# A change to a kernel

A Trainium2 kernel in raw Bass. Each change is traced through the code before it is run; then its result is given, and at the end why.

## The inputs

From the reference program:

~~~python
D_MODEL = 1024
BATCH = 1
SEQ = 1024
DEPTH = 1
D_MIX = 2 * D_MODEL
D_CONV = D_MIX // 2
D_LRU = D_MIX - D_CONV
CONV_GROUPS = 8
LRU_HEADS = 8
LRU_HEAD_DIM = D_LRU // LRU_HEADS
CONV_KERNEL = 31
SHORT_CONV = 4
LRU_C = 8.0
D_IN = 3 * D_CONV + 2 * D_LRU
EPS = 1e-6
GRID_W = 64
CTX_LEN = 256
N_MIXERS = 2
M_HEADS = 4
M_DV = D_MODEL // M_HEADS
M_DK = M_DV // 2
M_CHUNK = 128
M_PROJ = 2 * M_HEADS * M_DK + 2 * M_HEADS * M_DV + 4 * M_HEADS
F_GROUPS = 8
F_GROUP_DIM = D_MODEL // F_GROUPS
FFN_DIM = 2816
CONV_W = 3
_drawn_inputs = setup_inputs
def setup_inputs(seed=0):
    out = dict(first_inputs(seed))
    for name, value in second_inputs(seed + 1).items():
        if name != "x":
            out[name + "_2"] = value
    return out
def setup_inputs(seed=0):
    import zlib
    import numpy as np
    out = dict(_drawn_inputs(seed))
    spreads = {}
    factors = {'dw_b': 3.961,
     'cln_b': 6.651,
     'pw2_b': 3.675,
     'br': 8.0,
     'bi': 5.924,
     'ffn_conv_b_2': 7.823}
    for name, (base, spread) in spreads.items():
        noise = np.random.default_rng([zlib.crc32(name.encode()), seed]).standard_normal(out[name].shape)
        drawn = base * np.exp(spread * noise) if base else spread * noise
        out[name] = __import__('jax').numpy.asarray(drawn.astype(out[name].dtype))
    for name, factor in factors.items():
        out[name] = (out[name] * factor).astype(out[name].dtype)
    return out
~~~

## The kernel

This version passes the check below. Parts that the changes do not touch are left out, as marked.

~~~python
from contextlib import ExitStack
import concourse.bass as bass
from concourse import mybir
F32 = mybir.dt.float32
F32R = mybir.dt.float32r
ALU = mybir.AluOpType
ACT = mybir.ActivationFunctionType
ds = bass.ds
P = 128
EPS = 1e-6
BIG = 1e30
GRID = 64
def block_pair_kernel(nc, A, out):
    x, ctx = A["x"][0], A["ctx_2"][0]
    SEQ, D = x.shape
    CTX = ctx.shape[0]
    KD = D // P
    NT = SEQ // P
    NC = CTX // P
    TAPS = A["dw_w"].shape[1]
    SHORT = A["sc_w"].shape[1]
    FFN = A["ffn_down_w_2"].shape[1]
# ... lines 23 to 27 left out
    MP = A["m_in_w_2"].shape[2]
# ... lines 29 to 33 left out
    mod_w, w_in, pw2_w, w_out = A["mod_w"][0], A["w_in"][0], A["pw2_w"][0], A["w_out"][0]
    ada_w, m_in_w, m_out_w = A["ada_w_2"][0], A["m_in_w_2"][0], A["m_out_w_2"][0]
    up_w, down_w = A["ffn_up_w_2"][0], A["ffn_down_w_2"][0]
# ... lines 37 to 51 left out
    def place(name, src, n):
# ... lines 53 to 55 left out
        stage_rows.append((fill[0] // P, fill[0] % P, n, src))
# ... lines 57 to 59 left out
    for name in ("norm_g", "mod_b", "dw_b", "cln_g", "cln_b", "pw2_b", "sc_b", "br", "bi", "lam"):
        place(name, vec(A[name][0]), A[name].shape[1] // P)
    place("c", vec(A["c"][0]), KD)
    place("sc_w", A["sc_w"][0].rearrange("t (k p) -> (t k) p", p=P), SHORT * KD)
    for name in ("pre_mix_g_2", "post_mix_g_2", "pre_ffn_g_2", "post_ffn_g_2", "m_norm_g_2", "ffn_conv_b_2", "ada_b_2"):
        place(name, vec(A[name][0]), A[name].shape[1] // P)
    place("c_2", vec(A["c_2"][0]), KD)
    place("final_g", vec(A["final_g"]), KD)
    dw = A["dw_w"][0].rearrange("t (k p) -> (t k) p", p=P)
# ... lines 69 to 71 left out
    place("ffn_conv_w", A["ffn_conv_w_2"][0].rearrange("t (k p) -> (t k) p", p=P), 3 * KF)
    place("m_in_b", vec(A["m_in_b_2"][0][0:GATE_ROW]), GATE_ROW // P)
    place("gate_b", vec(A["m_in_b_2"][0][MP - P:MP]), 1)
    place("c_ctx", vec(A["c_ctx_2"]), KD)
    NST = (fill[0] + P - 1) // P
    with ExitStack() as ctxs:
        def sb(name, shape, dt=F32):
            return ctxs.enter_context(nc.sbuf_tensor(name, shape, dt))
        def sem(name):
            return ctxs.enter_context(nc.semaphore(name))
        sems = {}
        shared = {}
        def share(total, *events):
            at_count = 0
            for name, n in events:
                shared[name] = (total, at_count)
                at_count += n
# ... lines 89 to 95 stand in the diff
                        ("xT_sb", "hs_ok", NT)):
            share(f"{a}_then_{b}", (a, n), (b, 0))
        share("act_rows", ("side_tmp", (SIDE - 1) * (KD - 1)), ("ln_sq", KD), ("sq_ok", KD), ("ysq_ok", 2 * KD), ("zsq_ok", 2 * KD))
        share("dve_rows", ("side_read", KD - 1), ("ln_sub", KD), ("ln_sum", KD - 1), ("ln_t", KD), ("yconv_ok", KD), ("x1_ok", KD),
              ("x2n", KD), ("x2_sb", KD), *((f"{n}{h}", KD) for h in range(2) for n in ("x3_sb", "h2_t")))
        for n in range(4):
            share(f"tile_in{n}", (f"mod_in{n}", 32), (f"ada_in{n}", 16 * KD if n < 3 else 0), (f"late_in{n}", 16 * KD), (f"act_in{n}", 0))
        for s in range(2):
            share(f"cs_tile_in{s}", (f"mod_in{4 + s}", 32), (f"cs_in{s}", 0))
            share(f"res_tile_in{s}", (f"mod_in{6 + s}", 32), (f"res_in{s}", 0))
        for n, name in enumerate(("g_in", "g_high", "g_low")):
            share(f"x_in{n}_then_v_out{n}", (f"x_in{n}", 16), (name, KD * (32 if n == 0 else 1)), (f"v_out{n}", 0))
# ... lines 108 to 113 stand in the diff
            if name not in sems:
                sems[name] = sem(name)
            return sems[name]
        BEGIN_AT_ONE = ("cs_free0", "cs_free1", "res_free0", "res_free1", "msum_ok", "xs_ok",
                        "lru_y", "v_ok", "cs_out", "proj_out0", "proj_out1", "h_out0", "h_out1",
                        "ffn_conv", "ffn_silu", "act_sb",
                        "cs_sb", "p_ok", "num_free", "act_out", "bx", "h_sb0", "h_sb1")
        def at(name, n):
            return ev(name), n + (1 if name in BEGIN_AT_ONE else shared.get(name, (name, 0))[1])
        with nc.sbuf_tensor("mod_tiles", [P, 2 * KD, SEQ], F32) as mod_t:
            pass
        XH = sb("XH", [P, KD, SEQ], F32R)
        XL = sb("XL", [P, KD, SEQ], F32R)
        with nc.sbuf_tensor("ctx_memory", [P, 4 * SEQ], F32) as ctx_mem:
            pass
        XCH = sb("XCH", [P, KD, CTX], F32R)
        XCL = sb("XCL", [P, KD, CTX], F32R)
        raw = [sb(f"raw{s}", [P, KD, P]) for s in range(2)]
        wh = [sb(f"wh{s}", [P, KD, P], F32R) for s in range(2)]
        wl = [sb(f"wl{s}", [P, KD, P], F32R) for s in range(2)]
        B1 = sb("B1", [P, KD, SEQ])
        with nc.sbuf_tensor("combined_tokens", [P, 4, KD // 2, SEQ // 2], F32R) as CT:
            pass
        B2 = sb("B2", [P, KD, SEQ])
        VP = SEQ + 32
        LP = SEQ + 4
        SCR = sb("SCR", [P, VP + LP + 5 * SEQ])
        PV = sb("PV", [P, NST * P])
        NJ = TAPS + SHORT + 6
        PJ = sb("PJ", [P, KD, NJ])
        ident = sb("ident", [P, P])
        avg = sb("avg", [P, P])
        mask = [sb(f"mask{d}", [P, P]) for d in range(2)]
        CA = sb("CA", [P, KD, 4])
        MOD = sb("MOD", [P, 3 * KD])
        ADA = sb("ADA", [P, 6 * KD, 2])
        SC = sb("SC", [P, 9, KD])
# ... lines 151 to 156 stand in the diff
        PJd = sb("PJd", [P, NJ])
        PJa = sb("PJa", [P, NJ])
        lam4 = sb("lam4", [P, 4, KD])
        BD = sb("BD", [P, KD // 2])
        US = sb("US", [P, SEQ // 2])
        rec_t = [sb(f"rec{d}", [P, HEADS]) for d in range(2)]
        PSA = ctxs.enter_context(nc.psum_tensor("PS", [P, 4 * SEQ], F32))
        PS = [PSA[:, SEQ * b:SEQ * (b + 1)] for b in range(4)]
        lxpad = SCR[:, VP:VP + LP]
        T = [SCR[:, 0:SEQ], SCR[:, VP:VP + SEQ]] + [SCR[:, VP + LP + SEQ * n:VP + LP + SEQ * (n + 1)] for n in range(5)]
# ... lines 167 to 174 left out
        side_t = [b2[:, n * D:(n + 1) * D] for n in range(3)] + [T[5]] + [b2[:, n * D:(n + 1) * D] for n in range(3)]
        gate_acc = ctx_mem[:, SEQ:2 * SEQ]
        def early_sums(n):
            return n if n <= KD else 2 * n - KD
        side_tmp = (T[4], T[2])
        late_acc = b1[:, 2 * ALL:2 * ALL + LATE * D]
        lru_out = [b2[:, n * D:(n + 1) * D] for n in (4, 5, 0, 1, 2)] + [T[0], T[1], T[3]]
        sq_t = (T[2], T[3], T[4])
        xsH = XCH[:].rearrange("p k t -> p (k t)")[:, 0:SEQ]
# ... lines 184 to 189 stand in the diff
        xs_t, r_t, i_t, a_t, msum_t = T[2:7]
        kctx = b1[:, 2 * ALL:2 * ALL + HQ // P * CTX].rearrange("p (h t) -> p h t", t=CTX)
        ctx_t = SCR[:, VP + LP + 3 * SEQ:].rearrange("p (c d) -> p c d", c=NC)
        HALF = SEQ // 2
        ORDER = sorted(range(NT), key=lambda c: (max(c, NT - 1 - c), -c))
        def strips(t, n):
            return t[:, 2 * n:2 * n + 2, HALF:SEQ]
        def halves(t):
            return t.rearrange("p (a t) -> p a t", a=2)
        def by_block(t):
            return t.rearrange("p a (b t) -> p a b t", t=P)
        H = [strips(mod_t[:, 0:KD, :], n) for n in range(4)] + [halves(ctx_mem[:, SEQ * n:SEQ * (n + 1)]) for n in range(4)]
        H_GATE = [strips(mod_t[:, KD:2 * KD, :], n) for n in range(4)] + [strips(B1, n) for n in range(4)]
# ... lines 203 to 242 left out
        def pcol(name, k=0):
            return PV[:, ds(k + col[name], 1)]
        def pvec(name, n):
            return PV[:, col[name]:col[name] + n]
# ... lines 247 to 250 left out
        M = []
        for d, flat in enumerate((b1, b2)):
# ... lines 253 to 262 left out
            for slot, (buf, off) in enumerate(((SCR, d * n_loaded), (flat, second_slot))):
# ... lines 264 to 275 left out
        COLS = b1[:, M[0]["cols"]:M[0]["cols"] + NCH * NCOL].rearrange("p (c n) -> p c n", n=NCOL)
# ... lines 277 to 284 left out
        landed = [sem("landed0"), sem("landed1")]
        hi_done, lo_done, unit_used = sem("hi_done"), sem("lo_done"), sem("unit_used")
        taken = [sem("psum_taken0"), sem("psum_taken1")]
# ... lines 288 to 340 left out
        PAIRS, HK = KF - 2, KD // 2
# ... lines 342 to 349 left out
        class Chain:
            def __init__(self, eng, name):
                self.eng, self.sem, self.base, self.i, self.n, self.k = eng, ev(name), 0, 0, 0, 0
# ... lines 353 to 357 left out
            def sig(self, ins):
                self.k += 1
                ins.then_inc(self.sem, 1)
            def wait(self, back=0):
                self.eng.wait_ge(self.sem, self.i * self.n + (self.base + self.k - back))
            def link(self, ins):
                self.sig(ins)
                self.wait()
# ... lines 366 to 384 left out
            return ORDER.index(j if d == 0 else NT - 1 - j)
        def indices(k, slot, d):
            n, x = 2 * k + slot, 4 * k + (2 * slot + d)
            return n, x, n + -NC, x + -2 * NC
        block = ctxs.enter_context(nc.Block())
        @block.sync
        def _(sp):
            def unit(U, slot, src, kc=KD):
                sp.wait_ge(lo_done, U + 1)
                sp.dma_start(raw[slot][:, 0:kc, :], src).then_inc(landed[slot], 16)
# ... lines 395 to 400 stand in the diff
                if U < 2 * KD:
                    unit(U, U % 2, cols_of(w_in, 0, KD, (1 - U % 2) * D + P * (U // 2)))
                    return
                i = (U - 2 * KD) // 3
                part = {lx_unit(i): 3, ls_unit(i): 4, cs_unit(i): 2}[U]
                unit(U, U % 2, cols_of(w_in, 0, KD, part * D + P * i))
            def gate_weights(i):
                if i:
                    sp.wait_ge(*at("g_low", i))
                for c, name in enumerate(("wr", "wi")):
                    sp.dma_start(g_raw[:, c:c + 1, :], A[name][0][i:i + 1].rearrange("h d e -> d h e")).then_inc(ev("g_in"), 16)
# ... lines 412 to 417 left out
            for t in range(2 * KD):
                k, c = t % KD, (D, 0)[t // KD]
                sp.dma_start(mod_t[:, t, :], mod_w[P * k:P * (k + 1), c:c + D]).then_inc(ev(f"mod_in{t // 2}"), 16)
            l1_load(0)
            l1_load(1)
            for q in range(KD):
                sp.wait_ge(*at(f"mod_in{q}", 32))
# ... lines 425 to 427 left out
            sp.dma_start(ctxT_d.rearrange("(k p) t -> p k t", p=P),
                         SCR[:, VP:VP + 2 * SEQ].rearrange("p (k t) -> p k t", k=KD)).then_inc(ev("ctxT_out"), 16)
# ... lines 430 to 489 left out
            def proj_store(e, s):
                sp.wait_ge(*at("proj_sb", e + 1))
                row = e - 1 if e <= QK_TILES else e - 1 + KD
                dst, src = (gates_d, stage[s][P - 4 * HEADS:P, :]) if e == 0 else \
                    (qkvo_d[NC:NCH, :, row, :].rearrange("c p t -> p c t"), stage[s][:, CTX:ALL].rearrange("p (c t) -> p c t", t=P))
                sp.dma_start(dst, src).then_inc(ev(f"proj_out{s}"), 16)
            def v_store(p):
                blocks, half = V_PASSES[p]
                for i, c in enumerate(blocks):
# ... lines 499 to 516 left out
            W = ALL // 16
# ... lines 518 to 525 left out
            sp.dma_start(v_bias, A["m_in_b_2"][0][2 * HQ:2 * HQ + D].rearrange("(o n) -> o n", o=1).to_broadcast([P, D])).then_inc(ev("v_bias_in"), 16)
# ... lines 527 to 530 left out
            sp.dma_start(lf_d.rearrange("h (a w) -> (h a) w", w=W), LS[:, 0, :]).then_inc(ev("lf_out"), 16)
            sp.wait_ge(*at("lf_out", 16))
# ... lines 533 to 537 left out
            def rows_store():
                sp.wait_ge(*at("rows_sb", 1))
                for q, (f, b) in enumerate(zip(RQ, UN)):
                    for d, r in enumerate((f[0:HEADS, :], b[32:32 + HEADS, :])):
                        row = (2 * q + d) * HEADS
                        dst, src = (rows_d[row:row + HEADS, :], r) if q < 3 else \
                            (um_d[d][:, (q - 3) * HEADS:(q - 2) * HEADS, :].rearrange("c h t -> h c t"), r.rearrange("h (c t) -> h c t", t=P))
                        sp.dma_start(dst, src).then_inc(ev("rows_out"), 16)
# ... lines 546 to 614 left out
            for n, c in enumerate(ORDER):
# ... lines 616 to 650 left out
            for g, (k0, kc) in enumerate(down):
# ... lines 652 to 668 left out
            for n, c in enumerate(ORDER):
# ... lines 670 to 674 left out
        def _(pool):
            step = Chain(pool, "pool_step")
            tt = nc.gpsimd.tensor_tensor
            def low(U, slot, kc=KD):
                pool.wait_ge(hi_done, U + 1)
                tt(wl[slot][:, 0:kc, :], raw[slot][:, 0:kc, :], wh[slot][:, 0:kc, :].bitcast(F32), ALU.subtract).then_inc(lo_done, 1)
            pool.sem_inc(lo_done, 2)
            nc.gpsimd.memset(ident[:], 0.0).then_inc(step.sem, 1)
            nc.gpsimd.memset(avg[:], 1.0 / D).then_inc(step.sem, 1)
# ... lines 684 to 689 stand in the diff
            nc.gpsimd.affine_select(out=ident[:], in_=ident[:], compare_op=ALU.not_equal, fill=1.0, base=0,
                                    pattern=[[-1, P]], channel_multiplier=1).then_inc(ev("consts"), 1)
            nc.gpsimd.affine_select(out=mask[0][:], in_=mask[0][:], compare_op=ALU.is_ge, fill=BIG, base=0,
                                    pattern=[[1, P]], channel_multiplier=-1).then_inc(ev("consts"), 1)
            nc.gpsimd.affine_select(out=mask[1][:], in_=mask[1][:], compare_op=ALU.is_ge, fill=BIG, base=0,
                                    pattern=[[-1, P]], channel_multiplier=1).then_inc(ev("consts"), 1)
            low(0, 0)
            low(1, 1)
            pool.wait_ge(*at("xl_L1", KD))
# ... lines 699 to 879 left out
        def _(act):
# ... lines 881 to 903 left out
                if g.n // 2 > 2:
                    with act.Fori(1, g.n // 2 - 1) as i:
                        pair(i, False, (kc, kc))
                pair(g.n // 2 - 1, False, (kc, kc_next))
            for c in range(NT // 2):
                act.dma_start(B1[:, 2 * c:2 * c + 2, :], x[2 * P * c:2 * P * (c + 1), :].rearrange("(c p) d -> p c d", p=P)).then_inc(ev(f"x_in{c}"), 16)
            act.dma_start(ctx_t, ctx.rearrange("(c p) d -> p c d", p=P)).then_inc(ev("ctx_tok"), 16)
            act.wait_ge(*at("consts", 3))
            for c in range(NT + NC):
                if c < NT:
# ... lines 914 to 923 stand in the diff
            act.wait_ge(*at("diag", 1))
            for c in range(NC):
                step.sig(f(ctx_t[:, c, :], ctx_t[:, c, :], ACT.Copy, scale=small[:, 2, NT + c:NT + c + 1]))
            step.wait()
            act.sem_inc(ev("ctxn"), 1)
            act.wait_ge(*at("ctxT_ps", 1))
            for c in range(NC):
                step.sig(f(SCR[:, VP:VP + 2 * SEQ].rearrange("p (k t) -> p k t", k=KD)[:, :, c * P:(c + 1) * P],
                           PS[c][:].rearrange("p (k t) -> p k t", k=KD), ACT.Copy))
            step.wait()
# ... lines 934 to 996 left out
            def ls_evac(i):
# ... lines 998 to 1000 left out
                f(ls_t, PS[0][:], ACT.Silu).then_inc(ev("ls_sb"), 1)
# ... lines 1002 to 1006 left out
            def cs_evac(i):
# ... lines 1008 to 1011 left out
                f(cs_t, PS[b][:], ACT.Silu).then_inc(ev("cs_sb"), 1)
# ... lines 1013 to 1083 left out
            for t in range(KD - 1):
# ... lines 1085 to 1087 left out
                if t == KD - 3:
                    act.wait_ge(*at("var_ps", 1))
                    f(small[:, 1, 0:NT], PS[3][:, 0:NT], ACT.Sqrt, bias=eps[:]).then_inc(ev("ln_sd"), 1)
            for k in range(KD):
# ... lines 1092 to 1096 left out
                step.link(f(T[2 + k % 2], B1[:, k, :], ACT.Silu, scale=pcol("cln_g", k), bias=pcol("cln_b", k)))
# ... lines 1098 to 1122 left out
            for t in range(CX.n):
# ... lines 1124 to 1129 left out
                if t == 1:
                    act.wait_ge(*at("stat1_ps", 1))
# ... lines 1132 to 1174 left out
            def weights(k, slot, d, seq):
# ... lines 1176 to 1182 left out
                for h in range(HEADS):
                    ins = f(m["M"][:, h, :], m["M"][:, h, :], ACT.Exp, scale=-1.0, bias=gate_col(COLS, 0, n, d)[:, h:h + 1])
                ins.then_inc(ev("e_ok"), 1)
# ... lines 1186 to 1196 left out
            def read_ssq(n):
                act.wait_ge(*at("hs_ok", n + 1))
                for h in range(HEADS):
                    p = slice(h * DV, (h + 1) * DV)
                    ins = f(T[6][:, p], head(n, h), ACT.Square, accum_out=small[:, 3, HEADS * (n % 4) + h:HEADS * (n % 4) + h + 1])
                step.link(ins)
# ... lines 1203 to 1304 left out
            def tok_high(i, k):
# ... lines 1306 to 1311 left out
                if i in (2, 3):
                    ins = f(dst, t, ACT.Copy)
                else:
                    ins = f(dst, t, ACT.Identity, bias=ADA[:, 3 * KD + HK + k, 0:1] if i == 4 else BD[:, k:k + 1])
                ins.then_inc(ev("xt_hi"), 1)
# ... lines 1317 to 1326 left out
            def first_silu(p):
                act.wait_ge(*at("ffn_conv", p + 1))
                act.wait_ge(*at("act_sb", p))
                f(T[3], T[1], ACT.Silu).then_inc(ev("ffn_silu"), 1)
# ... lines 1331 to 1343 left out
            def gate_silu(s):
                act.wait_ge(*at("cv_ok", 2 * s + 2))
                act.wait_ge(*at("act_sb", s + 2))
                f(T[3], T[1], ACT.Silu).then_inc(ev("ffn_silu"), 1)
# ... lines 1348 to 1411 left out
            for g, (k0, kc) in enumerate(down):
# ... lines 1413 to 1437 left out
        def _(pe):
            mm = nc.tensor.matmul
            def product(ps, w, kc, X, n, ready=None, before=0, release=None):
# ... lines 1441 to 1443 left out
                for k in range(kc):
                    if ready:
                        pe.wait_ge(*at(ready, before + k + 1))
                    for W, Y in ((wh[w], XHt), (wl[w], XHt), (wh[w], XLt)):
                        for c in range(0, n, step_n):
                            last = mm(ps[:, c:c + step_n], W[:, k, :], Y[:, k, c:c + step_n], start=(seen == 0), stop=(seen == total - 1))
# ... lines 1450 to 1457 left out
            def opening(g, ready, ahead, between={}):
                for step_n in range(KD + ahead):
                    if step_n in between:
                        between[step_n]()
                    for s, k in ((0, step_n), (1, step_n - ahead)):
# ... lines 1463 to 1470 left out
                        for n, (W, Y) in enumerate(((wh[w], XH), (wl[w], XH), (wh[w], XL))):
                            for c in range(0, SEQ, 512):
                                last = mm(ps[:, c:c + 512], W[:, k, :], Y[:, k, c:c + 512], start=(k == 0 and n == 0), stop=(k == KD - 1 and n == 2))
# ... lines 1474 to 1492 left out
            def stat(ps, *srcs, event):
                for c in range(0, SEQ, 512):
                    for n, src in enumerate(srcs):
                        last = mm(ps[:, c:c + 512], avg[:], src[:, c:c + 512], start=(n == 0), stop=(n == len(srcs) - 1))
                last.then_inc(ev(event), 1)
            def token_sums(ps, *srcs, event):
                for c in range(NT):
                    for n, src in enumerate(srcs):
                        last = mm(ps[:, c:c + 1], src[:, P * c:P * (c + 1)], avg[:, 0:1], start=(n == 0), stop=(n == len(srcs) - 1))
# ... lines 1502 to 1506 left out
            pe.sem_inc(unit_used, 2)
            pe.sem_inc(taken[0], 1)
            pe.sem_inc(taken[1], 1)
            pe.wait_ge(*at("consts", 3))
            for c in range(NT):
                if c % 2 == 0:
                    pe.wait_ge(*at(f"x_in{c // 2}", 16))
                if c >= 2:
                    pe.wait_ge(*at("xT_sb", c - 1))
# ... lines 1516 to 1525 stand in the diff
            last.then_inc(ev("r_ps"), 1)
            pe.wait_ge(*at("ctxn", 1))
            pe.wait_ge(*at("xT_sb", NT))
            for c in range(NC):
# ... lines 1530 to 1541 stand in the diff
                    for c in range(KD):
                        mm(PS[2][:, 2 * EARLY * KD + c:2 * EARLY * KD + c + 1], gate_acc[:, c * P:(c + 1) * P], ones[:], start=True, stop=True)
                for c in range(KD):
                    for v in range(2):
                        last = mm(PS[2][:, 2 * (KD * h + c) + v:2 * (KD * h + c) + v + 1], ada_acc[h][v][:, c * P:(c + 1) * P], ones[:], start=True, stop=True)
                last.then_inc(ev("ada_used"), 1)
            def gates(i):
                pe.wait_ge(*at("g_low", i + 1))
                pe.wait_ge(*at("xsh", i + 1))
                b = 0 if i < KD - 1 else 1
# ... lines 1552 to 1556 left out
                for n, (W, Y) in enumerate(((g_wh, xsH), (g_wl, xsH), (g_wh, xsL))):
                    if n == 2:
                        pe.wait_ge(*at("xsl", i + 1))
                    for c, ps in enumerate((PS[2], PS[b])):
                        for h in range(0, SEQ, 512):
                            last = mm(ps[:, h:h + 512], W[:, c, :], Y[:, h:h + 512], start=(n == 0), stop=(n == 2))
# ... lines 1563 to 1579 left out
            def late_chunk_opening(g, ready):
                for s, k0, k1 in ((0, 0, KD - 1), (1, 0, KD - 3), (0, KD - 1, KD), (1, KD - 3, KD)):
# ... lines 1582 to 1585 left out
                    for k in range(k0, k1):
                        pe.wait_ge(*at(ready, k + 1))
                        for n, (W, Y) in enumerate(((wh[w], XH), (wl[w], XH), (wh[w], XL))):
                            for c in range(0, SEQ, 512):
                                last = mm(ps[:, c:c + 512], W[:, k, :], Y[:, k, c:c + 512], start=(k == 0 and n == 0), stop=(k == KD - 1 and n == 2))
# ... lines 1591 to 1593 left out
            for t in range(2, KD):
                if t == 3:
                    pe.wait_ge(*at("msum_ok", KD))
                    pe.wait_ge(*at("r_ok", KD))
                    stat(PS[2], msum_t, event="mean_ps")
                elif t == KD - 2:
                    pe.wait_ge(*at("ln_sum", KD - 1))
                    token_sums(PS[3], T[5], event="var_ps")
                elif t == KD - 1:
                    pe.wait_ge(*at("ln_diag", 1))
                    stat(PS[3], T[6], event="ln_r")
# ... lines 1605 to 1610 left out
            for t in range(CX.n):
                if t == 2:
# ... lines 1613 to 1615 left out
                    for c in range(NT):
                        mm(PS[2][:, 2 * c:2 * c + 2], T[3][:, P * c:P * (c + 1)], SC[:, 3, 0:2], start=True, stop=False)
                        for q, src in enumerate((T[4], T[6])):
                            last = mm(PS[2][:, 2 * c + q:2 * c + q + 1], src[:, P * c:P * (c + 1)], avg[:, 0:1], start=False, stop=q == 1)
                    last.then_inc(ev("stat1_ps"), 1)
# ... lines 1621 to 1623 left out
            stat(PS[3], T[6], event="n1_r2")
            pe.wait_ge(*at("n1_diag1", 1))
            stat(PS[2], T[3], event="n1_r1")
# ... lines 1627 to 1647 left out
            def v_pass(p, blocks):
                for u in range(4):
# ... lines 1650 to 1652 left out
                    for kk in range(V_STEP):
                        k = V_STEP * u + kk
                        for i, c in enumerate(blocks):
# ... lines 1656 to 1658 left out
                            for m, (X, W) in enumerate(((X_H, W_H), (X_H, W_L), (X_L, W_H))):
                                last = mm(v_bank(V_BLOCKS * p + i), X[:, k, t0:t0 + P], W[:, kk, :], start=(k == 0 and m == 0), stop=(k == KD - 1 and m == 2))
# ... lines 1661 to 1663 left out
            for p, (blocks, _) in enumerate(V_PASSES):
# ... lines 1665 to 1668 left out
            for c in range(LATE * KD):
                last = mm(LATE_PS[:, c:c + 1], late_acc[:, c * P:(c + 1) * P], ones[:], start=True, stop=True)
            last.then_inc(ev("late_ps"), 1)
            pe.wait_ge(*at("gate_rows_in", 16))
            for c in range(NCH):
                last = nc.tensor.transpose(PS[3][:, NCOL * c:NCOL * (c + 1)], ROWS[:, P * c:P * (c + 1)], ident[0:NCOL, 0:NCOL])
# ... lines 1675 to 1679 left out
            def scores(k, slot, d, seq):
# ... lines 1681 to 1686 left out
                if not is_final(x):
                    if x:
                        pe.wait_ge(*at("kw_ok", x))
                    for h in range(HEADS):
                        last = nc.tensor.transpose(KT[:, h * P:(h + 1) * P], m["k"][:, h, :], ident[:])
                    last.then_inc(ev("t_ps"), 1)
                if seq:
                    if y:
                        pe.wait_ge(*at("p_ok", y))
                    for h in range(HEADS):
                        last = mm(QK[:, h * P:(h + 1) * P], m["k"][:, h, :], m["q"][:, h, :], start=True, stop=True)
                    last.then_inc(ev("s_ps"), 1)
            def heads(k, slot, d, seq):
# ... lines 1700 to 1702 left out
                def outputs(h):
                    if y:
                        pe.wait_ge(*at("num_free", HEADS * (y - 1) + h + 1))
                    mm(num_bank(h), w["p"][:, h, :], m["va"][:, h, :], start=True, stop=False)
                    mm(num_bank(h), w["q2"][:, h, :], w["C"][:, h, :], start=False, stop=True).then_inc(ev("num_ps"), 1)
                def update(h):
# ... lines 1709 to 1713 left out
                    mm(DC[h % 2], w["kw"][:, h, :], m["va"][:, h, :], start=True, stop=True).then_inc(ev("dc_ps"), 1)
# ... lines 1715 to 1732 left out
            def read_transposes(n):
# ... lines 1734 to 1746 left out
                for k in range(KD):
                    last = nc.tensor.transpose(PS[b][:, k * P:(k + 1) * P], block_of(n, k), ident[:])
# ... lines 1749 to 1753 left out
            def piece(ps, w, X, k, c, n):
                for m, (W, Y) in enumerate(((wh[w], XH), (wl[w], XH), (wh[w], XL))):
                    last = mm(ps[:, c:c + n], W[:, k, :], Y[:, k, c:c + n], start=(k == 0 and m == 0), stop=(k == KD - 1 and m == 2))
# ... lines 1757 to 1777 left out
            def half_mean(ps, *srcs, event):
                for n, src in enumerate(srcs):
                    last = mm(part(ps, 1), avg[:], src, start=(n == 0), stop=(n == len(srcs) - 1))
                last.then_inc(ev(event), 1)
            def square_mean(h, k):
# ... lines 1783 to 1785 left out
                last = mm(part(PS[3], 1), avg[:], xsq_part(h, k), start=(k == 0), stop=(k == KD - 1))
                if k == KD - 1:
                    last.then_inc(ev(f"n3_ps{h}"), 1)
            def squares_at(t):
                at_chunk = {KD + 4: (1, 3, 5, 6, 7), KD + 5: (0, 1, 2)}.get(t, ())
                first = 0 if t == KD + 4 else 5
                return {c: (lambda k=first + n: square_mean(0, k)) for n, c in enumerate(at_chunk)}
# ... lines 1793 to 1832 left out
            def pair_product(s, i):
# ... lines 1834 to 1848 left out
                for k in range(HK):
                    for n, (W, Y) in enumerate(((W_H, X_H), (W_L, X_H), (W_H, X_L))):
                        ins = mm(bank, W[:, k, :], Y[:, k, :], start=(k == 0 and n == 0), stop=(k == HK - 1 and n == 2))
                ins.then_inc(ev("q_used"), 1)
# ... lines 1853 to 1856 left out
            for g, (k0, kc) in enumerate(down[:LAST]):
                group(G7[g], "xl_G7", k0, f"x_used_G7{g}", kc)
            def last_piece(t, k):
                h, w, b = t // KD, (G7[LAST].U + t) % 2, (G7[LAST].T + t) % 2
                for m, (W, Y) in enumerate(((wh[w], XH), (wl[w], XH), (wh[w], XL))):
                    c = HALF * h
                    last = mm(PS[b][:, c:c + HALF], W[:, k, :], Y[:, k, c:c + HALF], start=(k == 0 and m == 0), stop=(k == LAST_KC - 1 and m == 2))
# ... lines 1864 to 1874 left out
            def out_block(n, k):
                return nc.tensor.transpose(PS[OUT_BANK[n]][:, k * P:(k + 1) * P], B1[:, k, n * P:(n + 1) * P], ident[:])
# ... lines 1877 to 1903 left out
            for t in range(2, 2 * KD):
                if t == KD + 1:
                    pe.wait_ge(*at("zssq_ok", KD + 1))
                    half_mean(PS[2], part(T[0], 0), event="n4_ps0")
# ... lines 1908 to 1918 left out
            half_mean(PS[2], part(T[0], 1), part(T[3], 1), event="n4_ps1")
# ... lines 1920 to 1923 left out
        def _(dve):
            step = Chain(dve, "dve_step")
            V = nc.vector
            def log1p(e, s, z, p):
                step.link(V.tensor_scalar(s, e, 2.0, None, ALU.add))
                step.link(V.reciprocal(s, s))
                step.link(V.tensor_tensor(s, e, s, ALU.mult))
                step.link(V.tensor_tensor(z, s, s, ALU.mult))
                n = LOG1P_TERMS
                step.link(V.tensor_scalar(p, z, 1.0 / (2 * n + 1), 1.0 / (2 * n - 1), ALU.mult, ALU.add))
                for t in range(n - 2, -1, -1):
# ... lines 1935 to 1969 stand in the diff
            dve.sem_inc(ev("mod_ok"), 1)
            dve.wait_ge(*at("r_ps", 1))
            def h_low(k):
                dve.wait_ge(*at("xh_L1", k + 1))
                V.scalar_tensor_tensor(out=XL[:, k, :], in0=T[5 + k % 2], scalar=MOD[:, k:k + 1], in1=XH[:, k, :].bitcast(F32),
                                       op0=ALU.add, op1=ALU.subtract).then_inc(ev("xl_L1"), 1)
            dve.wait_ge(*at("ctxT_ps", 1))
            for k in range(KD):
                if k >= 2:
                    dve.wait_ge(*at("xl_L1", k - 1))
# ... lines 1980 to 1983 left out
            dve.wait_ge(*at("pv", 1))
# ... lines 1985 to 1995 left out
            for n, name in enumerate(("sc_b", "br", "bi")):
# ... lines 1997 to 1999 left out
            def short_conv(i):
# ... lines 2001 to 2008 left out
                n, acc = TAPS + 1, PS[2][:]
                step.link(V.tensor_scalar(acc, lxpad[:, 0:SEQ], PJ[:, i, n:n + 1], PJ[:, i, n + SHORT:n + SHORT + 1], ALU.mult, ALU.add))
                for t in range(1, SHORT):
                    ins = V.scalar_tensor_tensor(out=acc if t < SHORT - 1 else xs_t, in0=lxpad[:, t:t + SEQ], scalar=PJ[:, i, n + t:n + t + 1],
                                                 in1=acc, op0=ALU.mult, op1=ALU.add)
                    if t < SHORT - 1:
                        step.link(ins)
                ins.then_inc(ev("xs_ok"), 1)
            def conv_steps(first, end):
                for n in range(first, end):
                    j = min(n // STEPS, KD - 1)
                    back = n - j * STEPS
                    v, acc = B1[:, j, :], PS[3]
# ... lines 2022 to 2024 left out
                    if back == 0:
                        dve.wait_ge(*at("v_ok", j + 1))
                        step.link(V.tensor_copy(acc[:, 0:1], PJ[:, j, TAPS:TAPS + 1]))
                    elif back == 1 and side:
                        dve.wait_ge(*at("side_sum", (SIDE - 1) * (j + 1)))
                        step.link(V.scalar_tensor_tensor(out=acc[:, 1:SEQ], in0=v[:, 0:SEQ - 1], scalar=tap(1), in1=side_t[j][:, 1:SEQ],
                                                         op0=ALU.mult, op1=ALU.add))
                        dve.sem_inc(ev("side_read"), 1)
                    elif back == 1:
                        step.link(V.tensor_scalar(acc[:, 1:SEQ], v[:, 0:SEQ - 1], tap(1), PJ[:, j, TAPS:TAPS + 1], ALU.mult, ALU.add))
                    elif back < (TAPS - SIDE if side else TAPS):
                        step.link(V.scalar_tensor_tensor(out=acc[:, back:SEQ], in0=v[:, 0:SEQ - back], scalar=tap(back), in1=acc[:, back:SEQ],
                                                         op0=ALU.mult, op1=ALU.add))
                    else:
                        V.scalar_tensor_tensor(out=v, in0=v, scalar=tap(0), in1=acc[:], op0=ALU.mult, op1=ALU.add).then_inc(ev("conv_ok"), 1)
# ... lines 2040 to 2050 left out
            def add_product(acc, w, k, v, out=None):
                if k == 0:
                    return V.tensor_scalar(acc, w, CA[:, 0, 2 + v:3 + v], None, ALU.mult)
                return V.scalar_tensor_tensor(out=acc if out is None else out, in0=w, scalar=CA[:, k, 2 + v:3 + v], in1=acc, op0=ALU.mult, op1=ALU.add)
            def gate_sum():
                for n in range(KD):
                    dve.wait_ge(*at(f"ada_in{n % 3}", 16 * (n // 3 + 1)))
                    if n:
                        dve.wait_ge(*at("ada_summed", n))
                        V.scalar_tensor_tensor(out=PS[2][:] if n < KD - 1 else gate_acc, in0=ada_t[n % 3], scalar=CA[:, n, 0:1], in1=PS[2][:],
                                               op0=ALU.mult, op1=ALU.add).then_inc(ev("ada_summed"), 1)
                    else:
                        V.tensor_scalar(PS[2][:], ada_t[n % 3], CA[:, 0, 0:1], None, ALU.mult).then_inc(ev("ada_summed"), 1)
# ... lines 2064 to 2066 left out
                    dve.wait_ge(*at(f"ada_in{n % 3}", 16 * (n // 3 + 1)))
                    for v in range(2):
                        dve.wait_ge(*at("ada_summed", max(early_sums(n) + v - 1, KD)))
                        add_product(PS[2 + v][:], ada_t[n % 3], k, v, ada_acc[h][v] if k == KD - 1 else None).then_inc(ev("ada_summed"), 1)
            def g1_high(k):
                dve.wait_ge(*at("lru_y", k + 1))
                dve.wait_ge(*at("x_used_L1", k + 1))
                V.tensor_copy(XH[:, k, :], lru_out[k]).then_inc(ev("xh_G1"), 1)
            def g1_low(k):
                dve.wait_ge(*at("xh_G1", k + 1))
# ... lines 2077 to 2082 stand in the diff
            dve.wait_ge(*at("ada_summed", early_sums((1 + EARLY) * KD)))
            conv_steps(0, CONV_AT[0])
            dve.wait_ge(*at("ada_used", EARLY))
            step.link(V.tensor_tensor(MOD[:, 2 * KD:3 * KD], PS[2][:, 2 * EARLY * KD:(2 * EARLY + 1) * KD], pvec("mod_b", 3 * KD)[:, 2 * KD:3 * KD], ALU.add))
            step.link(V.tensor_scalar(SC[:, 1, :], MOD[:, 2 * KD:3 * KD], 1.0, None, ALU.add))
            V.tensor_copy(ADA[:, 0:EARLY * KD, :], PS[2][:, 0:2 * EARLY * KD].rearrange("p (c t) -> p c t", t=2)).then_inc(ev("ada_sb"), 1)
            for i in range(KD):
                short_conv(i)
                if i == KD - 1:
                    dve.wait_ge(*at("xsh", i + 1))
# ... lines 2093 to 2122 left out
            step.sig(V.tensor_copy(SC[:, 3, 0:1], avg[:, 0:1]))
            step.sig(V.tensor_tensor(SC[:, 3, 1:2], SC[:, 2, KD - 1:KD], avg[:, 0:1], ALU.mult))
            step.wait()
            dve.sem_inc(ev("sc_ok"), 1)
            dve.wait_ge(*at("mean_ps", 1))
# ... lines 2128 to 2138 left out
            dve.wait_ge(*at("ln_r", 1))
# ... lines 2140 to 2220 left out
            for dst, q, event in ((T[6], 1, "n1_diag"), (T[3], 0, "n1_diag1")):
                V.tensor_tensor(dst.rearrange("p (c t) -> p c t", t=P), ident[:].rearrange("p (o t) -> p o t", o=1).to_broadcast([P, NT, P]),
                                bc(small[:, 3, NT * q:NT * (q + 1)], P), ALU.mult).then_inc(ev(event), 1)
            dve.wait_ge(*at("n1_r2", 1))
# ... lines 2225 to 2227 left out
            for k in range(KD):
# ... lines 2229 to 2234 left out
                if k == 1:
                    dve.wait_ge(*at("n1_r1", 1))
# ... lines 2237 to 2245 left out
            def reverse(dst, src):
                for a, b in ((0, CTX), (CTX, ALL)):
                    step.link(V.tensor_copy(dst[32:32 + HEADS, a:b], src[32:32 + HEADS, a:b][:, ::-1]))
# ... lines 2249 to 2388 left out
            def half_reciprocal(name, ps, src, h):
                dve.wait_ge(*at(f"{name}_sd{h}", 1))
                V.reciprocal(part(ps, 1), src).then_inc(ev(f"{name}_diag{h}"), 1)
# ... lines 2392 to 2419 left out
            def tok_low(i, k):
# ... lines 2421 to 2423 left out
                if i in (2, 3):
                    ins = V.tensor_tensor(L_t[:, k, :], tok(k + HK if i == 2 else k, 0), high, ALU.subtract)
                elif i == 4:
                    ins = stt(out=L_t[:, k, :], in0=tok(k + HK, 1), scalar=ADA[:, 3 * KD + HK + k, 0:1], in1=high, op0=ALU.add, op1=ALU.subtract)
                else:
                    ins = stt(out=L_t[:, k, :], in0=tok(k, 1), scalar=BD[:, k:k + 1], in1=high, op0=ALU.add, op1=ALU.subtract)
                ins.then_inc(ev("xt_lo"), 1)
# ... lines 2431 to 2452 left out
            def bank_sum(s, n):
# ... lines 2454 to 2460 left out
                dst, src = ((g0, u), (u, u), (g1, u), (g1, g1), (u, u), (v1, u), (v0, u))[n]
                V.tensor_tensor(dst, bank_of(7 * s + i), src, ALU.add).then_inc(ev("sum_ok"), 1)
# ... lines 2463 to 2504 left out
            for g, (k0, kc) in enumerate(down):
                def down_evac(t, s, i, ps, tk, g=g):
                    row = B1[:, ds(t, 1), :].rearrange("p a t -> p (a t)")
                    ins = V.tensor_copy(row, ps[:]) if g == 0 else V.tensor_tensor(row, ps[:], row, ALU.add)
                    ins.then_inc(ev("z_ok"), 1)
# ... lines 2510 to 2543 left out
_INS = ["x", "c", "norm_g", "mod_w", "mod_b", "w_in", "dw_w", "dw_b", "cln_g", "cln_b", "pw2_w", "pw2_b", "sc_w", "sc_b",
        "wr", "br", "wi", "bi", "lam", "w_out", "final_g", "c_2", "ctx_2", "c_ctx_2", "ada_w_2", "ada_b_2", "pre_mix_g_2",
# ... lines 2546 to 2563 left out
~~~

## The check

Each version is built for the chip and then run in the instruction-level simulator with its race detector on. The run must end, and the outputs must be finite and agree with the reference within bounds. A version can fail by a data race, a semaphore race, a deadlock, NaN or inf, wrong values, a read of memory that it has not written, or a refusal by the build. The simulator fills memory that was never written with NaN and refuses most reads of bytes that still belong to an earlier tile.

## Change 1, to the kernel above

~~~diff
--- before.py
+++ after.py
@@ -89,7 +89,7 @@
         share("x_high", ("xh_L1", KD), ("xh_G1", KD), ("xh_G2", KD), ("xh_G3", KD), ("xh_c", KD), ("xh_Gx", KD), ("xh_r", NT), ("xh_G6", 2 * KD), ("xh_G7", KF))
         share("x_low", ("xl_L1", KD), ("xl_G1", KD), ("xl_G2", KD), ("xl_G3", KD), ("xl_c", KD), ("xl_Gx", KD), ("xl_r", NT), ("xl_G6", 2 * KD), ("xl_G7", KF))
         share("dve_stage", *((n, 1) for n in ("stage_zero", "pv", "diag", "mod_ok", "pj", "sc_ok", "ln_diag", "n1_ms", "n1_diag", "n1_diag1", "n1_copy", "lf_sb", "rows_sb", "rec_zero", "h_rec0", "h_rec1", "n2_diag0", "n3_diag0", "n2_diag1", "n3_diag1", "n4_diag0", "n4_diag1")))
-        share("pe_stage", *((n, 1) for n in ("stage_ps", "r_ps", "ctxT_ps", "mean_ps", "var_ps", "ln_r", "stat1_ps", "n1_r2", "n1_r1", *(f"{n}{h}" for h in range(2) for n in ("n2_ps", "n3_ps")), "n4_ps0", "n4_ps1")))
+        share("pe_stage", *((n, 1) for n in ("c_ps", "stage_ps", "r_ps", "ctxT_ps", "mean_ps", "var_ps", "ln_r", "stat1_ps", "n1_r2", "n1_r1", *(f"{n}{h}" for h in range(2) for n in ("n2_ps", "n3_ps")), "n4_ps0", "n4_ps1")))
         share("act_stage", *((n, 1) for n in ("rms", "lam_e", "ctxn", "ln_sd", "n1_sd1", "n1_sd2", "f_e", "n2_sd0", "n3_sd0", "n2_sd1", "n3_sd1", "n4_sd0", "n4_sd1")))
         for a, b, n in (("xsh", "w_ok", KD), ("xsl", "va_ok", KD), ("i_ok", "kw_ok", KD), ("r_ok", "t_ps", KD), ("th_ok", "e_ok", KD),
                         ("m2", "q2_ok", KD), ("mult_ok", "d_ok", KD), ("lx_sb", "s_ps", KD), ("ls_sb", "den_ps", KD), ("a_ok", "num_ps", KD),
@@ -108,6 +108,7 @@
         share("x_in3_then_v_bias_in", ("x_in3", 16), ("g_used", KD), ("v_bias_in", 0))
         for a, b, n in (("xT_ps", "v_ps", NT), ("h_t", "v_sb", KD)):
             share(f"{a}_then_{b}", (a, n), (b, 0))
+        share("c_in_then_lf_out", ("c_in", 16), ("lf_out", 0))
         share("pool_stage", ("msum_zero", 1), ("pads_zero", 1))
         def ev(name):
             name = shared.get(name, (name, 0))[0]
@@ -151,6 +152,7 @@
         eps = sb("eps", [P, 1])
         spare = sb("spare", [P, 1])
         ones = sb("ones", [P, 1])
+        zero = sb("zero", [P, 2 * KD])
         small = sb("small", [P, 6, 16])
         mprev = sb("mprev", [36, NCH])
         PJc = sb("PJc", [P, NJ])
@@ -184,6 +186,8 @@
         xsL = XCL[:].rearrange("p k t -> p (k t)")[:, 0:SEQ]
         g_wh, g_wl = (XCL[:].rearrange("p k t -> p (k t)")[:, SEQ + 2 * P * n:SEQ + 2 * P * (n + 1)].rearrange("p (c n) -> p c n", c=2) for n in range(2))
         g_raw = US[:, 0:2 * P].rearrange("p (c n) -> p c n", c=2)
+        c_rows, C_PS = SCR[:, NST * P:(NST + 1) * P], PS[2][:, NST * P:(NST + 1) * P]
+        BY_PE = {0: (2, 3, 4), 1: (KD - 1,)}
         MOD_PS = PS[2][:, SEQ // 2:SEQ // 2 + 3 * KD]
         LATE_PS = PS[2][:, SEQ // 2:SEQ // 2 + LATE * KD]
         cn = B1[:, 4:6, :].rearrange("p a (b t) -> p (a b) t", t=CTX)
@@ -395,6 +399,7 @@
             for name in BEGIN_AT_ONE:
                 sp.sem_inc(ev(name), 1)
             sp.wait_ge(*at("stage_zero", 1))
+            sp.dma_start(c_rows[0:KD, :], A["c"][0].rearrange("(k p) -> k p", p=P)).then_inc(ev("c_in"), 16)
             for t, r, n, src in stage_rows:
                 sp.dma_start(SCR[r:r + n, t * P:(t + 1) * P], src).then_inc(ev("stage_in"), 16)
             def l1_load(U):
@@ -684,6 +689,7 @@
             nc.gpsimd.memset(mask[0][:], 0.0).then_inc(step.sem, 1)
             nc.gpsimd.memset(mask[1][:], 0.0).then_inc(step.sem, 1)
             nc.gpsimd.memset(eps[:], EPS).then_inc(step.sem, 1)
+            nc.gpsimd.memset(zero[:], 0.0).then_inc(step.sem, 1)
             nc.gpsimd.memset(ones[:], 1.0).then_inc(step.sem, 1)
             step.k = 6
             step.wait()
@@ -914,10 +920,13 @@
                     act.wait_ge(*at(f"x_in{c // 2}", 16))
                 else:
                     act.wait_ge(*at("ctx_tok", 16))
+                if c == 5:
+                    act.wait_ge(*at("c_ps", 1))
+                    f(CA[:, :, 0], C_PS[:, 0:KD], ACT.Silu).then_inc(ev("ca"), 1)
                 step.link(f(PS[3][:], B1[:, c, :] if c < NT else ctx_t[:, c - NT, :], ACT.Square, accum_out=small[:, 0, c:c + 1]))
             f(small[:, 1, 0:NT + NC], small[:, 0, 0:NT + NC], ACT.Sqrt, scale=1.0 / D, bias=eps[:]).then_inc(ev("rms"), 1)
             act.wait_ge(*at("pv", 1))
-            for n, name in enumerate(("c", "c", "c_2", "c_ctx")):
+            for n, name in ((1, "c"), (2, "c_2"), (3, "c_ctx")):
                 f(CA[:, :, n], pvec(name, KD), ACT.Silu).then_inc(ev("ca"), 1)
             step.link(f(lam4[:, 0, :], pvec("lam", KD), ACT.Abs))
             f(lam4[:, 1, :], lam4[:, 0, :], ACT.Exp, scale=-1.0).then_inc(ev("lam_e"), 1)
@@ -1516,10 +1525,27 @@
                 for k in range(KD):
                     last = nc.tensor.transpose(PS[c % 2][:, k * P:(k + 1) * P], B1[:, c, k * P:(k + 1) * P], ident[:])
                 last.then_inc(ev("xT_ps"), 1)
+                if c == 3:
+                    pe.wait_ge(*at("c_in", 16))
+                    nc.tensor.transpose(C_PS, c_rows, ident[:]).then_inc(ev("c_ps"), 1)
             pe.wait_ge(*at("stage_in", 16 * len(stage_rows)))
+            pe.wait_ge(*at("ca", 1))
             for t in range(NST):
                 last = nc.tensor.transpose(PS[2][:, t * P:(t + 1) * P], SCR[:, t * P:(t + 1) * P], ident[:])
             last.then_inc(ev("stage_ps"), 1)
+            def mod_columns(q, src, column, last=False):
+                for c in range(KD):
+                    n = KD * (1 - q) + c
+                    ins = mm(MOD_PS[:, n:n + 1], src[:, c * P:(c + 1) * P], column, start=False, stop=last and c == KD - 1)
+                return ins
+            def mod_tile(q, k, last=False):
+                t = KD * q + k
+                pe.wait_ge(*at(f"mod_in{t // 2}", 32))
+                return mod_columns(q, mod_t[:, t, :], CA[:, k, 0:1], last)
+            pe.wait_ge(*at("pv", 1))
+            mm(MOD_PS[:, 0:2 * KD], avg[:], zero[:], start=True, stop=False)
+            for k in BY_PE[0][:2]:
+                mod_tile(0, k)
             pe.wait_ge(*at("diag", 1))
             for c in range(2):
                 last = mm(PS[3][:, 512 * c:512 * c + 512], avg[:], T[3][:, 512 * c:512 * c + 512], start=True, stop=True)
@@ -1530,12 +1556,13 @@
                 for k in range(KD):
                     last = nc.tensor.transpose(PS[c][:, k * P:(k + 1) * P], ctx_t[:, c, k * P:(k + 1) * P], ident[:])
             last.then_inc(ev("ctxT_ps"), 1)
-            pe.wait_ge(*at("pv", 1))
-            for q, (acc, c0) in enumerate(((T[4], KD), (T[0], 0))):
-                pe.wait_ge(*at("mod_sum", q + 1))
-                for c in range(KD):
-                    last = mm(MOD_PS[:, c0 + c:c0 + c + 1], acc[:, c * P:(c + 1) * P], ones[:], start=True, stop=True)
-                last.then_inc(ev("mod_sum_used"), 1)
+            for k in BY_PE[0][2:]:
+                mod_tile(0, k)
+            pe.wait_ge(*at("mod_sum", 1))
+            mod_columns(0, T[4], ones[:]).then_inc(ev("mod_sum_used"), 1)
+            pe.wait_ge(*at("mod_sum", 2))
+            mod_columns(1, T[0], ones[:])
+            mod_tile(1, BY_PE[1][0], True).then_inc(ev("mod_sum_used"), 1)
             def ada(h):
                 pe.wait_ge(*at("ada_summed", early_sums((1 + EARLY) * KD)))
                 if h == 0:
@@ -1935,35 +1962,40 @@
                     step.link(V.tensor_tensor(p, p, z, ALU.mult))
                     step.link(V.tensor_scalar(p, p, 1.0 / (2 * t + 1), None, ALU.add))
                 step.link(V.scalar_tensor_tensor(out=p, in0=s, scalar=2.0, in1=p, op0=ALU.mult, op1=ALU.mult))
-            V.memset(SCR[:, 0:NST * P], 0.0).then_inc(ev("stage_zero"), 1)
+            V.memset(SCR[:, 0:(NST + 1) * P], 0.0).then_inc(ev("stage_zero"), 1)
             for c in range(NT):
                 dve.wait_ge(*at("xT_ps", c + 1))
                 V.tensor_copy(B2[:, :, c * P:(c + 1) * P], PS[c % 2][:].rearrange("p (k t) -> p k t", k=KD)).then_inc(ev("xT_sb"), 1)
-            dve.wait_ge(*at("stage_ps", 1))
-            V.tensor_copy(PV[:], PS[2][:, 0:NST * P]).then_inc(ev("pv"), 1)
-            dve.wait_ge(*at("rms", 1))
             dve.wait_ge(*at("consts", 3))
             def diagonals(dst, n, event):
                 step.link(V.reciprocal(small[:, 2, 0:n], small[:, 1, 0:n]))
                 step.link(V.tensor_scalar(small[:, 3, 0:NT], small[:, 2, 0:NT], float(D), None, ALU.mult))
                 V.tensor_tensor(dst.rearrange("p (c t) -> p c t", t=P), ident[:].rearrange("p (o t) -> p o t", o=1).to_broadcast([P, NT, P]),
                                 bc(small[:, 3, 0:NT], P), ALU.mult).then_inc(ev(event), 1)
+            BY_DVE = [[k for k in range(KD) if k not in BY_PE[q]] for q in range(2)]
+            def mod_sum(q, n):
+                o, k = (T[4], T[0])[q], BY_DVE[q][n]
+                t = KD * q + k
+                dve.wait_ge(*at(f"mod_in{t // 2}", 32))
+                if n == 0:
+                    ins = V.tensor_scalar(o, mod_t[:, t, :], CA[:, k, 0:1], None, ALU.mult)
+                else:
+                    ins = V.scalar_tensor_tensor(out=o, in0=mod_t[:, t, :], scalar=CA[:, k, 0:1], in1=o, op0=ALU.mult, op1=ALU.add)
+                if n < len(BY_DVE[q]) - 1:
+                    step.link(ins)
+                else:
+                    ins.then_inc(ev("mod_sum"), 1)
+            dve.wait_ge(*at("ca", 1))
+            mod_sum(0, 0)
+            dve.wait_ge(*at("stage_ps", 1))
+            V.tensor_copy(PV[:], PS[2][:, 0:NST * P]).then_inc(ev("pv"), 1)
+            mod_sum(0, 1)
+            dve.wait_ge(*at("rms", 1))
             diagonals(T[3], NT + NC, "diag")
-            def mod_sum(q):
-                o = (T[4], T[0])[q]
-                for k in range(KD):
-                    t = KD * q + k
-                    dve.wait_ge(*at(f"mod_in{t // 2}", 32))
-                    if k == 0:
-                        ins = V.tensor_scalar(o, mod_t[:, t, :], CA[:, 0, 0:1], None, ALU.mult)
-                    else:
-                        ins = V.scalar_tensor_tensor(out=o, in0=mod_t[:, t, :], scalar=CA[:, k, 0:1], in1=o, op0=ALU.mult, op1=ALU.add)
-                    if k < KD - 1:
-                        step.link(ins)
-                ins.then_inc(ev("mod_sum"), 1)
-            dve.wait_ge(*at("ca", 4))
-            for q in range(2):
-                mod_sum(q)
+            for n in range(2, len(BY_DVE[0])):
+                mod_sum(0, n)
+            for n in range(len(BY_DVE[1])):
+                mod_sum(1, n)
             dve.wait_ge(*at("mod_sum_used", 2))
             step.link(V.tensor_tensor(MOD[:, 0:2 * KD], MOD_PS[:, 0:2 * KD], pvec("mod_b", 3 * KD)[:, 0:2 * KD], ALU.add))
             step.link(V.scalar_tensor_tensor(out=SC[:, 0, :], in0=MOD[:, KD:2 * KD], scalar=1.0, in1=pvec("norm_g", KD), op0=ALU.add, op1=ALU.mult))
@@ -2077,6 +2109,7 @@
                 V.tensor_tensor(XL[:, k, :], lru_out[k], XH[:, k, :].bitcast(F32), ALU.subtract).then_inc(ev("xl_G1"), 1)
             dve.wait_ge(*at("ctxT_out", 16))
             dve.wait_ge(*at("xl_L1", KD))
+            dve.wait_ge(*at("ca", 4))
             gate_sum()
             for h in range(EARLY):
                 ada_sum(h)
~~~

### Trace

1. Hunks in order.
- `pe_stage` gains `c_ps` at its head.
- A new shared semaphore `c_in_then_lf_out` holds `c_in` (16), then `lf_out`.
- A new buffer `zero` is [P, 16] fp32.
- New views are `c_rows` (SCR columns NST*P to (NST+1)*P) and `C_PS` (the same columns of PS[2]); `BY_PE` is a new dict of tile indices.
- SP loads `c` into `c_rows[0:KD]`.
- Pool gains a memset of `zero`.
- ACT writes CA column 0 at c == 5, and columns 1 to 3 after `pv`.
- PE transposes `c_rows` at c == 3, waits for `ca`, and accumulates some mod tiles into `MOD_PS`.
- DVE widens its first memset, splits `mod_sum`, and sums only the `BY_DVE` tiles.
- A wait for `ca` 4 moves in front of `gate_sum`.

2. Geometry. The listed rows are 96 for the first ten names, then 8, 32, 40 + ffn_conv_b + 48, 8, 8, 248, 66, the m_in_b rows, 1 and 8. With 22 for ffn_conv_b and 24 for m_in_b, the sum is 609, so NST is 5. The body of `place` is left out. `C_PS` is then PS[2] columns 640:768, in that tensor's second bank. `MOD_PS` is 512:528 of the same bank for the two halves. `c_rows` is SCR 640:768, inside T[0]. All are in bounds.

3. Space in bytes per partition:
- XH and XL 65536, XCH and XCL 16384, raw/wh/wl 24576, B1 and B2 65536: 172032.
- SCR 7204*4 = 28816: 200848. PV 2560: 203408. PJ 1312: 204720.
- ident, avg and masks 2048: 206768. CA, MOD, ADA and SC 896: 207664.
- US 2048, small 384, three PJ copies 492, lam4 128 and the small rest about 100: near 210816.
- `zero` adds 64, giving about 210880 against about 208 KiB. About 2 KiB remains, so the build has room.

4. Is every byte of `c_rows` written before PE reads 128 rows? `V.memset(SCR[:, 0:(NST + 1) * P], 0.0)` covers rows 8 to 127. SP waits for `stage_zero` before the DMA. PE waits for `c_in` 16, the full DMA count, and `consts` 3 covers `ident`. The new DMA comes first in the SP queue and does not share the semaphore of `stage_in`. `lf_out` now waits at 16 + 16 = 32, and its DMA increments far later.

5. `pe_stage` values: `c_ps` meets 1, `stage_ps` 2 and `r_ps` 3. PE issues them in that order, and matmuls complete in order. ACT at c == 5 waits for 1. PE reaches c == 3 needing `xT_sb` 2, which DVE supplies from the first two transposes. No cycle passes through ACT.

6. Does anything touch bank 5 while ACT reads `C_PS`? PE writes PS[0] and PS[1] for c = 4 to 7, then stops at `pe.wait_ge(*at("ca", 1))` before the stage transposes. ACT's squares go to PS[3]. That wait keeps the stage transposes off the bank.

7. `ca` counts: one early increment and three from `((1, "c"), (2, "c_2"), (3, "c_ctx"))`, four in all as before. DVE and PE wait for 1 and use only column 0. ACT then writes columns 1 to 3 while they read column 0. The elements differ, so no bytes overlap. Columns 2 and 3 are first needed in the printed ada sums, after the moved wait for 4.

8. Deadlock around DVE. After eight xT copies it waits for `consts`, then `ca` 1, then runs `mod_sum(0, 0)` on tile 0, needing `mod_in0` 32. `stage_ps` needs `ca` 1 and the stage DMAs, none of which needs DVE's next step. `pv` follows, PE resumes, and DVE does tile 1, waits for `rms` and makes `diag`. PE does tiles 2 and 3, then waits for `diag`. ACT's `rms` needs nothing from PE beyond `c_ps`. The chain runs forward.

9. Tile coverage. q = 0: DVE does 0, 1, 5, 6, 7 and PE does 2, 3 before `diag`, 4 after. q = 1: DVE does 0 to 6 and PE does k = 7, tile 15, `mod_in7`. Each tile counts once. The column is `KD * (1 - q) + c`, which is 8 + c for q = 0 and c for q = 1, matching the removed `((T[4], KD), (T[0], 0))`.

10. PSUM accumulation. After `pv`, `mm(MOD_PS[:, 0:2 * KD], avg[:], zero[:], start=True, stop=False)` clears the bank's bits and writes zeros into columns 0 to 15, setting their bits. By the Trainium skill's PSUM page, later matmuls without `first_mm` add where the bit is set. Every later one has `start=False`. The matmuls in between go to PS[3], PS[0] and PS[1], so no other start clears bank 5. Most columns never see `stop=True`; the same page says `last_mm` behaves as 0x0 on the chip, and here the last matmul before DVE's read has `stop=True`. DVE reads after `mod_sum_used` 2, with the second increment on the last matmul.

11. Operands: stationary [128, 128] fp32 slices against [128, 1] fp32 columns, both in SBUF, output in PSUM. `avg` and `zero` are both fp32. All are legal.

12. Reuse of T[4], T[0] and mod_t. `mod_sum(0, 0)` writes T[4] earlier. Printed neighbours are ctx_t (T[5], T[6]) and the ctxT region, which ends before T[3]. T[0] is first written by `mod_sum(1, 0)`, after `stage_ps`, so the stage rows and `c_rows` have been read. XH and XL alias mod_t; PE's last read of it precedes `mod_sum_used` 2, then `mod_ok`. The place where the ada loads land is in left-out lines.

13. Pool count. The memsets are ident, avg, mask0, mask1, eps, `zero` and ones: seven increments. `step.k = 6` stands unchanged. The wait therefore passes after the first six and omits ones. The affine_selects need only ident and the masks, items 1, 3 and 4, which are covered. Can a consumer read ones early? The `consts` increments come on later Pool instructions. PE waits for `consts` 3, and the ScalarE/VectorE/GpSimdE queues are strict FIFO by the PSUM page. That FIFO statement alone is thin for eight Q7 cores, though each core does its own share in order and an instruction completes only when all eight are done.

14. Consequence for later Pool chain use: any `step.link` there would wait for a value one too low, so its own instruction would not be covered. A dependent Pool pair could then be unordered. No printed Pool line after `step.wait()` uses `step`; lines 699 to 879 are left out. This stays an open risk.

15. Weighing. The counter mismatch of step 13 is the only irregularity, harmless in every printed use and a data race only if an unseen Pool link relies on it. Reshared semaphores, bank order, bits and tile coverage hold. The riskiest new access is PE accumulating in bank 5 beside staged data, closed by `pe.wait_ge(*at("pv", 1))` and the zero matmul. The forecast is a pass, with a data race as the main alternative.

Verdict before the run: it passes the check (chance of passing: 62 in 100).

### Result

The version passed the check. It also gave the right result on a Trainium2 chip.

## Why change 1 passed

A near version failed with a data race:

~~~text
PsumBankConflict: PSUM bank conflict (core 0): PE WRITE(PS) and the earlier Activation READ(PS) both use PSUM bank 5, partitions 0-31, and nothing orders them: the earlier instruction is Activation instruction #11 and engine PE is only synchronized with Activation instructions through #0.
Prior Instruction I-2371 : ACT Activation wait:S[pe_stage]>=1 out=[dt.float32@CA_set:[[32, 128], [4, 8]]] in=[dt.float32@PS_set+2816:[[4096, 128], [1, 8]], 0, 1, 0] func=ActivationFunctionType.Silu  update:S[ca]++1
[cut]
~~~

From that version to this one:

~~~diff
--- before.py
+++ after.py
@@ -1530,4 +1530,5 @@
                     nc.tensor.transpose(C_PS, c_rows, ident[:]).then_inc(ev("c_ps"), 1)
             pe.wait_ge(*at("stage_in", 16 * len(stage_rows)))
+            pe.wait_ge(*at("ca", 1))
             for t in range(NST):
                 last = nc.tensor.transpose(PS[2][:, t * P:(t + 1) * P], SCR[:, t * P:(t + 1) * P], ident[:])
@@ -1536,5 +1537,5 @@
                 for c in range(KD):
                     n = KD * (1 - q) + c
-                    ins = mm(MOD_PS[:, n:n + 1], src[:, c * P:(c + 1) * P], column, start=False, stop=last)
+                    ins = mm(MOD_PS[:, n:n + 1], src[:, c * P:(c + 1) * P], column, start=False, stop=last and c == KD - 1)
                 return ins
             def mod_tile(q, k, last=False):
@@ -1544,5 +1545,4 @@
             pe.wait_ge(*at("pv", 1))
             mm(MOD_PS[:, 0:2 * KD], avg[:], zero[:], start=True, stop=False)
-            pe.wait_ge(*at("ca", 1))
             for k in BY_PE[0][:2]:
                 mod_tile(0, k)
@@ -1560,5 +1560,5 @@
                 mod_tile(0, k)
             pe.wait_ge(*at("mod_sum", 1))
-            mod_columns(0, T[4], ones[:], True).then_inc(ev("mod_sum_used"), 1)
+            mod_columns(0, T[4], ones[:]).then_inc(ev("mod_sum_used"), 1)
             pe.wait_ge(*at("mod_sum", 2))
             mod_columns(1, T[0], ones[:])
~~~

The tightest place is PSUM bank 5. PE transposes the `c` rows into `C_PS`, and ACT reads that with `f(CA[:, :, 0], C_PS[:, 0:KD], ACT.Silu)`. After its x transposes for c = 4 to 7, which go to PS[0] and PS[1], PE runs the `NST` stage transposes. `PS_set+2816` puts `C_PS` at column 768 of PS[2], so `NST` is 6. The transposes for t = 4 and 5 fill columns 512 to 767, in the same bank as that read.

The addresses differ, but the PSUM skill page and the message both apply the rule by bank: two engines on one bank and quadrant must be ordered. `pe.wait_ge(*at("ca", 1))`, placed before the transposes, orders them, because ACT's Silu itself increments `ca`.

In the near version that wait stood after `mm(MOD_PS[:, 0:2 * KD], avg[:], zero[:], start=True, stop=False)`. The message names ACT's read at bank 5 and says PE is synchronized with Activation only through #0. The part shown names no PE instruction. Likely it is the t = 4 stage transpose, since the zero matmul comes after `pv`, which DVE signals only after its own `ca` wait. The change to `stop=` orders nothing.

The accumulation also holds: the zero matmul sets the bits of columns 0 to 15 after `pv`, and no later start hits bank 5 before DVE reads `MOD_PS`.

The trace in hindsight. Step 6 decided it: the `ca` wait keeps the stage transposes off bank 5 while ACT reads. Step 2 is false in "so NST is 5" and "PS[2] columns 640:768" and "`c_rows` is SCR 640:768". The message's offset gives 2816 − 2048 = 768, so NST is 6 and both ranges are 768:896. The step guessed at the left-out body of `place`; the bank stays 5. Step 3 is false in "PV 2560": 6 * 128 * 4 = 3072, so the sum is near 211392 and under 1500 bytes remain, not "About 2 KiB". Step 13's count of seven memsets against `step.k = 6` is right. The pass shows that the check finds no fault from it; the Pool lines behind step 14's doubt remain left out.

To carry over. When a small early result is put in a PSUM bank that a later bulk write also enters, check that the writing engine is ordered after the reader's read (here by a wait for the reader's own increment) before its first write to that bank, even where the columns are disjoint.
